# A change to a kernel

A Trainium2 kernel in raw Bass. Each change is traced through the code before it is run; then its result is given, and at the end why.

## The inputs

From the reference program:

~~~python
D_MODEL = 2048
BATCH = 1
SEQ = 256
DEPTH = 1
D_MIX = D_MODEL
SB_HEAD_DIM = 64
SB_WIDTH = D_MIX // 4
SB_HEADS = SB_WIDTH // SB_HEAD_DIM
SSM_WIDTH = D_MIX // 4
SSM_GROUP_CH = 16
SSM_GROUPS = SSM_WIDTH // SSM_GROUP_CH
SSM_STATE = 64
DIFF_WIDTH = D_MIX - SB_WIDTH - SSM_WIDTH
DIFF_HEAD_DIM = 64
DIFF_V_DIM = 2 * DIFF_HEAD_DIM
DIFF_HEADS = DIFF_WIDTH // DIFF_V_DIM
IN_COLS = 3 * SB_WIDTH + SSM_WIDTH + 3 * DIFF_WIDTH
N_GROUPS = 4
EXPERTS_PER_GROUP = 8
N_EXPERTS = N_GROUPS * EXPERTS_PER_GROUP
TOP_K_IN_GROUP = 2
D_EXPERT = D_MODEL // 4
Q_BLOCK = 128
EPS = 1e-6
kernel_name = 'hybrid_sb_s5_diffattn_hmoe'
~~~

The reference program's inputs, by name, type and shape:

~~~text
x: float32 [1, 256, 2048]
norm_mix_g: float32 [1, 2048]
w_in: float32 [1, 2048, 5120]
sb_norm_g: float32 [1, 512]
ssm_lam_re: float32 [1, 32, 64]
ssm_lam_im: float32 [1, 32, 64]
ssm_b_re: float32 [1, 32, 64, 16]
ssm_b_im: float32 [1, 32, 64, 16]
ssm_c_re: float32 [1, 32, 16, 64]
ssm_c_im: float32 [1, 32, 16, 64]
ssm_d: float32 [1, 32, 16]
ssm_log_dt: float32 [1, 32]
ssm_w_glu: float32 [1, 512, 512]
ssm_b_glu: float32 [1, 512]
ssm_norm_g: float32 [1, 512]
diff_lq1: float32 [1, 64]
diff_lk1: float32 [1, 64]
diff_lq2: float32 [1, 64]
diff_lk2: float32 [1, 64]
diff_subln_g: float32 [1, 128]
w_out: float32 [1, 2048, 2048]
norm_ffn_g: float32 [1, 2048]
router_group_w: float32 [1, 2048, 4]
router_group_b: float32 [1, 4]
router_expert_w: float32 [1, 4, 2048, 8]
router_expert_b: float32 [1, 4, 8]
expert_w1: float32 [1, 32, 2048, 512]
expert_w3: float32 [1, 32, 2048, 512]
expert_w2: float32 [1, 32, 512, 2048]
final_norm_g: float32 [2048]
~~~

## The kernel

This version passes the check below. Parts that the changes do not touch are left out, as marked.

~~~python
import concourse.bass as bass
from concourse import mybir
from contextlib import ExitStack
import math
D = 2048
T = 256
P = 128
TB = T // P
DC = D // P
SBW = D // 4
SBH = SBW // 64
SSW = D // 4
SG, SN, SC = SSW // 16, 64, 16
ST = SG * SN // P
DFH = (D - SBW - SSW) // 128
IN_COLS = 3 * SBW + SSW + 3 * (D - SBW - SSW)
NG, EPG = 4, 8
NE = NG * EPG
# ... lines 19 to 22 left out
QSCALE = 64 ** -0.5
NEG = -1e30
UW = 4096
# ... lines 26 to 38 left out
BLOCKS = ([("u", 0, 3 * SBW)] + [("sbq", 0, 0), ("sbk", 0, SBW), ("sbv", 0, 2 * SBW)]
          + [(k, i, 3 * SBW + SSW + o * (D - SBW - SSW) + 512 * i)
             for i in range(2) for o, k in enumerate(("dfq", "dfk", "dfv"))])
NB = len(BLOCKS)
# ... lines 43 to 46 left out
UNITS_A = 2 * NB + len(OUT_UNITS)
# ... lines 48 to 52 left out
DF_SUMS = 22
def rows_out(n):
# ... lines 55 to 60 stand in the diff
P_GLU = Y_STEP[-1] + 3
P_SB = P_GLU + 4
# ... lines 63 to 65 left out
def build(nc, x, norm_mix_g, w_in, sb_norm_g, lam_re, lam_im, b_re, b_im, c_re, c_im, ssm_d, log_dt,
          w_glu, b_glu, ssm_norm_g, lq1, lk1, lq2, lk2, subln_g, w_out, norm_ffn_g,
          rg_w, rg_b, re_w, re_b, e_w1, e_w3, e_w2, final_g, out):
    F = mybir.dt.float32
# ... lines 70 to 76 left out
    with ctx:
        def sb(name, shape, dt=F):
            return ctx.enter_context(nc.sbuf_tensor(name, shape, dt))
        def sem(name):
            return ctx.enter_context(nc.semaphore(name))
        ring4_at = -(-nc.sbuf_base // 32) * 32
        ring4 = sb("ring4", [P, 4 * UW])
        reg_e = sb("reg_e", [P, 2 * UW])
# ... lines 85 to 88 left out
        reg_y = sb("reg_y", [P, DC * T])
        R = mybir.dt.float32r
        act_hi = nc.alloc_sbuf_tensor_at("act_hi", [P, DC, T], R, offset=reg_t_at)
        act_x = ring4[:, 2 * UW:3 * UW].rearrange("p (c t) -> p c t", t=T)
# ... lines 93 to 116 left out
        def v3(ap, b):
            return ap.rearrange("p (a b) -> p a b", b=b)
        xt = v3(reg_x[:, :], D)
        h_T = v3(reg_y[:, :], T)
# ... lines 121 to 127 stand in the diff
        s_ab = reg_d[:, 0:2048].rearrange("p (k r j t) -> p k r j t", k=2, r=2, t=T)
        s_v = reg_d[:, 2048:3072].rearrange("p (r j t) -> p r j t", r=2, t=T)
# ... lines 130 to 136 left out
        sq = v3(reg_s[:, 0:1024], T)
        sk = v3(reg_s[:, 1024:2048], T)
        sv = v3(reg_s[:, 3072:4096], 512)
        dq = v3(reg_d[:, 0:2048], T)
        dk = v3(reg_d[:, 2048:4096], T)
        dv = v3(reg_d[:, 6144:8192], 1024)
# ... lines 143 to 155 left out
        ident = sb("ident", [P, P])
        ones = sb("ones", [P, P])
# ... lines 158 to 168 left out
        prow = sb("prow", [DC, 4, P])
        pcol = sb("pcol", [P, 64])
        g_mix, g_ffn = pcol[:, 0:16], pcol[:, 16:32]
        g_sb, g_ssm, b_gl, d_sk = (pcol[:, 32 + 4 * i:36 + 4 * i] for i in range(4))
        g_df = pcol[:, 48:49]
        spar = reg_s[0:ST, 1024:1024 + 3 * P].rearrange("p (k n) -> p k n", n=P)
        sw = sb("sw", [P, 24, ST])
        scol = sw[:, 19:24, :]
        dt2 = sb("dt2", [ST, 2])
# ... lines 178 to 181 left out
        rmsc = sb("rmsc", [P, 16])
# ... lines 183 to 185 left out
        g_rows = sb("g_rows", [P, DC])
        g_slot = lamv[:, 3, 0:2 * QG].rearrange("p (q k) -> p q k", k=2)
        rg = lamv[:, 2, 0:4 * QG].rearrange("p (b q k) -> p b q k", b=2, k=2)
        psb = [ctx.enter_context(nc.psum_tensor(f"ps{i}", [P, 512], F)) for i in range(4)]
        ps45 = ctx.enter_context(nc.psum_tensor("ps45", [P, 1024], F))
        psb += [ps45[:, 0:512], ps45[:, 512:1024]]
        psb += [ctx.enter_context(nc.psum_tensor(f"ps{i}", [P, 512], F)) for i in (6, 7)]
# ... lines 193 to 198 stand in the diff
        row_hi = sem("row_hi")
        row_lo = sem("row_lo")
        row_used = sem("row_used")
# ... lines 202 to 205 left out
        lam_in = sem("lam_in")
        par_in = sem("par_in")
# ... lines 208 to 215 left out
        cst = sem("cst")
# ... lines 217 to 221 left out
        eps_set = sem("eps_set")
        w0_in = sem("w0_in")
# ... lines 224 to 229 stand in the diff
        x_lo = sem("x_lo")
        tr_done = sem("tr_done")
        tr_evac = sem("tr_evac")
        pT_done = sem("pT_done")
# ... lines 234 to 245 stand in the diff
        s_scan = sem("s_scan")
        s_out = sem("s_out")
# ... lines 248 to 274 left out
        d_y = sem("d_y")
        lam_sum = sem("lam_sum")
        lam_exp = sem("lam_exp")
        h_add = sem("h_add")
# ... lines 279 to 378 left out
        w2_v = e_w2.rearrange("l e (p h c) n -> p (l e) h c n", h=2, p=P)
        @block.sync
# ... lines 381 to 395 stand in the diff
                    for d in range(2):
                        sp.dma_start(cn[:, :, d, :], cv).then_inc(c_in, 16)
                for i, r in enumerate((lq1, lk1, lq2, lk2)):
                    sp.dma_start(lamv[:, i, :], r.broadcast_to([P, 64])).then_inc(lq_in, 16)
# ... lines 400 to 403 left out
                sp.dma_start(g_rows[:, :], norm_ffn_g.rearrange("l (p c) -> p (l c)", p=P)).then_inc(gr_in, 16)
                sp.dma_start(rbias[:, 0:NG], rg_b.broadcast_to([P, NG])).then_inc(rw_in, 16)
                sp.dma_start(rbias[:, NG:], re_b.rearrange("l g e -> l (g e)").broadcast_to([P, NE])).then_inc(rw_in, 16)
            for n in range(UNITS_A):
                s = n % SLOTS_A
                if n < 2 * NB:
                    c0 = BLOCKS[n // 2][2]
                    src = w_in_u[:, 8 * (n % 2):8 * (n % 2) + 8, c0:c0 + 512]
                else:
                    (c0, o), (c1, o1) = OUT_UNITS[n - 2 * NB][0], OUT_UNITS[n - 2 * NB][-1]
                    src = w_out_u[:, c0:c1 + 1, 512 * o:512 * o1 + 512]
                if n >= SLOTS_A:
                    if 8 * (n - SLOTS_A + 1) <= R0:
                        sp.wait_ge(row_used, 8 * (n - SLOTS_A + 1))
# ... lines 418 to 420 left out
                if n == 0:
                    sp.dma_start(dst[:, 0:4, :], src[:, 0:4, :]).then_inc(w0_in, 16)
                    sp.dma_start(dst[:, 4:8, :], src[:, 4:8, :]).then_inc(ring_in[s], 16)
                else:
                    sp.dma_start(dst, src).then_inc(ring_in[s], 16)
                if n == 1:
                    later_parameters()
                if n == 12:
                    sp.wait_ge(sy_used, ST)
                    for b in range(TB):
                        sp.dma_start(xt[:, b, :], x_v[:, b, :]).then_inc(x2_in, 16)
            def item(n_, e):
                for k in range(6):
# ... lines 434 to 436 left out
                    src = w[:, ds(e, 1), k % 2, :, :]
                    sp.dma_start(unit(s) if k < 4 else unit2(s), src.rearrange("p e c n -> p (e c) n")).then_inc(ring_in[s], 16)
# ... lines 439 to 443 left out
            for k in range(6):
                s = slot_of(k)
                sp.wait_ge(slot_free, n_ * 6 + k + 1)
                src = (w1_v, w3_v, w2_v)[k // 2][:, NE - 1, k % 2, :, :]
                if k == 3:
                    for i in range(2):
                        c4 = slice(4 * i, 4 * i + 4)
                        sp.dma_start(unit(s)[:, c4, :], src[:, c4, :]).then_inc(tail_up[i], 16)
                elif k == 5:
                    for i in range(2):
                        w = slice(1024 * i, 1024 * i + 1024)
                        sp.dma_start(unit2(s)[:, :, w], src[:, :, w]).then_inc(tail_dn[i], 16)
                else:
                    sp.dma_start(unit(s) if k < 4 else unit2(s), src).then_inc(ring_in[s], 16)
# ... lines 458 to 462 left out
            sp.dma_start(fg, final_g.unsqueeze(0).broadcast_to([P, D])).then_inc(fg_in, 16)
# ... lines 464 to 470 left out
        def _(g):
            n = [0]
            def link(ins):
                n[0] += 1
                ins.then_inc(gchain, 1)
                g.wait_ge(gchain, n[0])
# ... lines 477 to 480 left out
            pick_ident.then_inc(cst, 1)
# ... lines 482 to 498 left out
            G.tensor_copy(iota_s[:, :], iota_i).then_inc(cst, 1)
# ... lines 500 to 517 left out
            def x_low(chunks):
                for c in chunks:
                    g.wait_ge(row_used, R0 - DC + X_ORDER.index(c) + 1)
                    G.tensor_tensor(act_lo[:, c, :], act_x[:, c, :], act_hi[:, c, :], ALU.subtract).then_inc(x_lo, 1)
# ... lines 522 to 538 left out
                item_landed(g.value_load(ids[0:1, ds(i_, 1)], min_val=0, max_val=NE - 1))
        @block.scalar
# ... lines 541 to 546 stand in the diff
            a.wait_ge(x_in[0], 16)
# ... lines 548 to 559 stand in the diff
                    i = row[0]
                    u, c = i // 8, i % 8
                    if c == 0:
                        a.wait_ge(ring_in[u % SLOTS_A], 16 * (u // SLOTS_A + 1))
                    if i - R0 >= BUFS:
                        a.wait_ge(row_used, i - BUFS + 1)
                    A.activation(w_hi[:, i % BUFS, :], unit(u % SLOTS_A)[:, c, :], cp).then_inc(row_hi, 1)
                    row[0] += 1
# ... lines 568 to 590 stand in the diff
            for i in range(2):
                A.activation(bT[:, :, i:4:2, :], at[2 + i][:, :].rearrange("p (k q n) -> p k q n", k=2, n=P), cp).then_inc(bT_evac, 1)
            def decay(p):
# ... lines 594 to 598 left out
                for i in range(2):
                    j = 2 * p + i
                    last = A.activation(s_rr[p % 2][:, i, 1:T], ones[:, 0:1].broadcast_to([P, T - 1]), cp, scale=scol[:, 0, j:j + 1])
                last.then_inc(s_decay, 1)
# ... lines 603 to 609 stand in the diff
            for p in range(2, 5):
                decay(p)
            evac(2)
            for p in range(5, ST // 2):
                decay(p)
            evac(3)
            highs(rows_done(Y_STEP[-1]))
            a.wait_ge(s_state, ST // 2)
            a.dma_start(glu_w[:, :, :], w_glu.rearrange("l (c p) n -> p (l c) n", p=P)).then_inc(glu_in, 16)
            for q in range(4):
                a.wait_ge(sy_evac, q + 1)
                A.activation(uT[:, q, :], uT[:, q, :], ACT.Gelu_apprx_tanh).then_inc(gelu_s, 1)
# ... lines 622 to 632 left out
            A.activation(rstd_t, at[2][:, 0:T], ACT.Sqrt, scale=1.0 / SSW, bias=lam_s[:, 6:7]).then_inc(nrt, 1)
            for hp in range(SBH // 2):
                p = P_SB + 3 * hp
                highs(rows_done(p))
                a.wait_ge(z_done, hp + 1)
                for k in range(2):
                    A.activation(sp_a[:, k, :], at[k][:, 0:384], ACT.Abs).then_inc(z_abs, 1)
                a.wait_ge(z_abs, 6 * hp + 2)
                if hp == 0:
                    a.wait_ge(nrt, 1)
                A.activation(sp_e[:, :, :], sp_a[:, :, :], ACT.Exp, scale=-1.0).then_inc(z_abs, 2)
                a.wait_ge(z_abs, 6 * hp + 4)
                A.activation(sp_a[:, :, :], sp_e[:, :, :], ACT.Ln, bias=1.0).then_inc(z_abs, 2)
                highs(rows_done(p + 2))
                a.wait_ge(z_cum, hp + 1)
                if hp:
                    a.wait_ge(sbo_done, hp)
# ... lines 650 to 653 left out
                a.wait_ge(sbo_done, hp + 1)
                A.activation(yT[:, hp, :], at[2][:, 0:T], cp).then_inc(sbo_evac, 1)
# ... lines 656 to 663 left out
            A.activation(rstd_t, at[3][:, 0:T], ACT.Sqrt, scale=1.0 / SBW, bias=lam_s[:, 6:7]).then_inc(nrt, 1)
# ... lines 665 to 673 left out
            def df_copy(h):
                a.wait_ge(d_pv, h + 1)
                A.activation(yT[:, 8 + h, :], at[3][:, (h % 2) * T:(h % 2) * T + T], cp).then_inc(d_y, 1)
            def df_squares(k):
                a.wait_ge(d_y, 4 * k + 4)
# ... lines 679 to 685 left out
            def y_high(k):
                a.wait_ge(row_used, 16 * (NB - 1) + 4 * k + 4)
                a.wait_ge(ny, (2, 1, 3, 4)[k])
                A.activation(act_hi[:, 4 * k:4 * k + 4, :], yT[:, 4 * k:4 * k + 4, :], cp).then_inc(y_hi, 1)
# ... lines 690 to 716 left out
            def h_squares(k):
                a.wait_ge(h_add, TB * (k + 1))
# ... lines 719 to 724 left out
            def h_high(k):
                for b in range(TB):
                    A.activation(h_hi[:, b, :, 32 * k:32 * k + 32], h_columns(b, k), cp).then_inc(hp_hi, 1)
            def h_evac(n_):
                a.wait_ge(tr_done, DC // 2 + n_ + 1)
# ... lines 730 to 753 left out
            A.activation(ident_r[:, :], ident[:, :], cp).then_inc(id_r, 1)
            a.wait_ge(h_rs, 1)
            A.activation(rmsc[:, 4:6], rmsc[:, 2:4], ACT.Sqrt).then_inc(achain, 1)
            a.wait_ge(rt_m, 1)
            A.activation(r_ex, r_xg, ACT.Exp).then_inc(rt_e, 1)
            def a_silu(n_):
                a.wait_ge(e_hT, n_ + 1)
                a.wait_ge(e_h, n_ + 1)
                A.activation(hs, psb[2][:, 0:256], ACT.Silu).then_inc(e_silu, 1)
            def a_up(g_, n_, q):
# ... lines 764 to 766 left out
                A.activation(v3(a1, P), psb[0][:, :].rearrange("p (q f) -> p f q", f=EC), cp,
                             scale=g_slot[:, q, 0:1]).then_inc(e_a1, 1)
            def a_down(i_, n_, q):
                a.wait_ge(e_dn, n_ + 1)
                a.wait_ge(e_comb, i_ * 8 + 1)
                for k in range(4):
                    if k == 2:
                        a.wait_ge(slot_free, used(n_, 6))
                    A.activation(y_hi_t[64 * q:64 * q + 64, 512 * k:512 * k + 512],
                                 psb[3 + k // 2][64 * (k % 2):64 * (k % 2) + 64, :], cp).then_inc(e_yhi, 1)
# ... lines 777 to 795 left out
            A.activation(hs, psb[2][:, 0:256], ACT.Silu).then_inc(e_silu, 1)
# ... lines 797 to 800 left out
            for c in range(4):
                A.activation(psb[FIN_BANK[1, c]][:, :], xt[:, 1, 512 * c:512 * c + 512], cp).then_inc(f_resa, 1)
            a_down(i_last, n_last, QE - 1)
            for b in (1, 0):
# ... lines 805 to 810 left out
                A.activation(rmsc[:, 4 + b:5 + b], rmsc[:, 2 + b:3 + b], ACT.Sqrt).then_inc(f_rt, 1)
        @block.vector
        def _(v):
            V = nc.vector
            n = [0]
            def link(ins):
                n[0] += 1
                ins.then_inc(vchain, 1)
                v.wait_ge(vchain, n[0])
            MAGIC = 1.5 * 2.0 ** 23
            def exp_rows(dst, src, k, f, t, kint):
                link(V.tensor_scalar(dst, src, -87.0, 88.0, ALU.max, ALU.min))
                src = dst
                link(V.tensor_scalar(t, src, 1.0 / math.log(2.0), MAGIC, ALU.mult, ALU.add))
                link(V.tensor_scalar(k, t, MAGIC, -126.0, ALU.subtract, ALU.max))
                link(V.tensor_scalar(k, k, 127.0, None, ALU.min))
                link(V.scalar_tensor_tensor(f, k, -0.693359375, src, ALU.mult, ALU.add))
                link(V.scalar_tensor_tensor(f, k, 2.12194440054690583e-4, f, ALU.mult, ALU.add))
                link(V.tensor_scalar(t, f, 1.0 / 5040, None, ALU.mult))
                for c in (1.0 / 720, 1.0 / 120, 1.0 / 24, 1.0 / 6, 0.5, 1.0):
                    link(V.scalar_tensor_tensor(t, t, c, f, ALU.add, ALU.mult))
# ... lines 832 to 837 stand in the diff
                                   accum_out=rmsc[:, 15:16]).then_inc(xsum, 1)
# ... lines 839 to 844 stand in the diff
            v.wait_ge(cst, 1)
# ... lines 846 to 862 stand in the diff
            link(V.tensor_tensor(R(2), R(0), R(16), ALU.mult))
            link(V.tensor_tensor(R(3), R(1), R(16), ALU.mult))
# ... lines 865 to 917 left out
            def c_gains():
# ... lines 919 to 925 left out
                for o, (f0, f1, op, sg) in enumerate(((fre, fim, ALU.subtract, 1.0), (fim, fre, ALU.add, -1.0))):
# ... lines 927 to 929 left out
                    for h in range(2):
                        last = V.tensor_scalar(crT[:, o, :, 16 * h:16 * h + 16], tc1[:, :, 16 * h:16 * h + 16],
# ... lines 932 to 937 stand in the diff
            now, nxt = (R(0), R(1)), (R(2), R(3))
# ... lines 939 to 944 stand in the diff
                    t1, t2, t3, t4 = (reg_d[:, 1024 * i:1024 * i + 1024].rearrange("p (j t) -> p j t", j=ST)[:, :, 0:w_] for i in range(4))
# ... lines 946 to 995 left out
            def s_skip(q):
                v.wait_ge(sy_used, 4 * q + 4)
                V.scalar_tensor_tensor(uT[:, q, :], uT[:, q, :], d_sk[:, q:q + 1], at[2 + q % 2][:, 0:T],
                                       ALU.mult, ALU.add).then_inc(sy_evac, 1)
            for p in range(ST // 2):
# ... lines 1001 to 1006 stand in the diff
            last = V.tensor_tensor(uT[:, :, :], uT[:, :, :], glu_s[:, :, :], ALU.mult)
            last.then_inc(glu_y, 1)
# ... lines 1009 to 1017 left out
            for i in range(2):
                link(V.tensor_tensor(lamv[:, 2 * i, :], lamv[:, 2 * i, :], lamv[:, 2 * i + 1, :], ALU.mult))
# ... lines 1020 to 1025 stand in the diff
                for k in range(2):
                    last = V.scalar_tensor_tensor(sp_t[:, k, :], at[k][:, 0:384], 0.0, sp_a[:, k, :], ALU.max, ALU.add)
# ... lines 1028 to 1066 left out
                w = slice(4 * k, 4 * k + 4)
                V.tensor_tensor(act_lo[:, w, :], yT[:, w, :], act_hi[:, w, :], ALU.subtract).then_inc(y_lo, 1)
# ... lines 1069 to 1074 stand in the diff
            y_low(1)
            df_norm(2, 2).then_inc(ny, 1)
            for h in range(4, DFH):
# ... lines 1078 to 1093 left out
            for k in range(4):
                v.wait_ge(row_used, rows_out((5, 5, 6, 8)[k]))
                for b in range(TB):
                    w = slice(512 * k, 512 * k + 512)
                    V.tensor_tensor(xt[:, b, w], out_bank(k, b)[:, :], xt[:, b, w], ALU.add).then_inc(h_add, 1)
                if k:
                    h_low(k - 1)
            v.wait_ge(tr_done, DC)
# ... lines 1102 to 1107 left out
            V.tensor_scalar(rmsc[:, 2:4], rmsc[:, 8:10], 1.0 / D, EPS, ALU.mult, ALU.add).then_inc(h_rs, 1)
# ... lines 1109 to 1111 left out
            V.reciprocal(rmsc[:, 10:12], rmsc[:, 4:6]).then_inc(h_rs, 1)
# ... lines 1113 to 1223 left out
            def v_gather(g_, nq, banks=BANKS, ms=range(DC // 2)):
                w = nq * SLOT
                for m in ms:
                    v.wait_ge(e_gath, g_ * 8 + m + 1)
                    V.tensor_tensor(xeT[m // 4][:, 2 * (m % 4):2 * (m % 4) + 2, 0:w],
                                    v3(psb[banks[m % 3]][:, :], QG * SLOT)[:, :, 0:w],
                                    g_rows[:, 2 * m:2 * m + 2].unsqueeze(2).broadcast_to([P, 2, w]), ALU.mult).then_inc(e_gev, 1)
            def v_gates(g_):
                v.wait_ge(e_gs, g_ + 1)
                V.tensor_copy(lamv[:, 3, 0:2 * QG], psb[7][:, 0:2 * QG]).then_inc(e_gsev, 1)
# ... lines 1234 to 1239 left out
            def v_hidden(n_):
                v.wait_ge(e_silu, n_ + 1)
                V.tensor_tensor(hT[:, :, :], v3(psb[2][:, 256:512], SLOT), v3(hs, SLOT), ALU.mult).then_inc(e_h, 1)
# ... lines 1243 to 1248 left out
            def v_add(i_, ks):
                for k in ks:
# ... lines 1251 to 1253 left out
                    V.tensor_tensor(xt[:, b, w], psb[6 + k % 2][:, :], xt[:, b, w], ALU.add).then_inc(e_acc, 1)
            def v_turned(i_):
                v.wait_ge(e_st, i_ + 1)
                V.tensor_copy(selT[:, :], psb[5][:, 0:T]).then_inc(e_stev, 1)
# ... lines 1258 to 1322 left out
            def v_residual(c):
                V.tensor_copy(psb[FIN_BANK[0, c]][:, :], xt[:, 0, 512 * c:512 * c + 512]).then_inc(f_resv, 1)
# ... lines 1325 to 1336 left out
            def f_mean(b):
                v.wait_ge(f_sq, 2 - b)
                link(V.reduce_sum(rmsc[:, 12 + b:13 + b], fin[:, 4 * b:4 * b + 4], axis=AX))
                V.tensor_scalar(rmsc[:, 2 + b:3 + b], rmsc[:, 12 + b:13 + b], 1.0 / D, EPS, ALU.mult, ALU.add).then_inc(f_rs, 1)
            def f_factor(b):
                v.wait_ge(f_rt, 2 - b)
                V.reciprocal(rmsc[:, 6 + b:7 + b], rmsc[:, 4 + b:5 + b]).then_inc(f_rs, 1)
# ... lines 1344 to 1358 left out
        def _(pe):
            M = nc.tensor.matmul
            TR = nc.tensor.transpose
            pe.wait_ge(cst, 1)
            def x_transposes(m, b):
                for k2 in range(2):
                    c = 2 * m + k2
                    last = TR(psb[m][:, k2 * T + b * P:k2 * T + b * P + P], xt[:, b, c * P:(c + 1) * P], ident[:, :])
# ... lines 1367 to 1371 left out
            for m in range(3):
                x_transposes(m, 1).then_inc(tr_done, 1)
# ... lines 1374 to 1406 stand in the diff
            row = [R0]
            def products(out, lhs, rhs, first, last_):
                for i, (p, q) in enumerate(((0, 0), (0, 1), (1, 0))):
# ... lines 1410 to 1416 left out
            def native_row(n_, cc, banks):
                u = 2 * n_ + cc // 8
                if u == 0 and cc == 0:
                    pe.wait_ge(w0_in, 16)
# ... lines 1421 to 1427 stand in the diff
                        last = M(banks[b][:, :], act_x[:, cc, b * P:(b + 1) * P], w, start=cc == 0, stop=cc == DC - 1,
                                 skip_group_check=True)
                else:
                    for ct in range(4):
                        last = M(banks[ct // 2][:, (ct % 2) * T:(ct % 2) * T + T], w[:, ct * P:(ct + 1) * P], act_x[:, cc, :],
                                 start=cc == 0 and ct % 2 == 0, stop=cc == DC - 1, skip_group_check=True)
                return last
            def project(part):
                n_ = part // 8
# ... lines 1437 to 1443 stand in the diff
                        native_row(n_, cc, banks).then_inc(row_used, 1)
                        continue
                    w = next_row()
                    if 16 * n_ + cc < R0 + DC:
                        pe.wait_ge(x_lo, X_ORDER.index(cc) + 1)
                    x_ = act_hi[:, cc, :], act_lo[:, cc, :]
                    if kind in ("sbv", "dfv"):
                        for b in range(TB):
                            last = products(banks[b][:, :], [t[:, b * P:(b + 1) * P] for t in x_], w, cc == 0, cc == DC - 1)
                    else:
                        for ct in range(4):
                            last = products(banks[ct // 2][:, (ct % 2) * T:(ct % 2) * T + T], [t[:, ct * P:(ct + 1) * P] for t in w], x_,
                                            cc == 0 and ct % 2 == 0, cc == DC - 1)
                    last.then_inc(row_used, 1)
# ... lines 1458 to 1464 stand in the diff
                for k in range(2):
                    for j in (2 * pair, 2 * pair + 1):
                        rows = slice(32 * (j % 4), 32 * (j % 4) + 32)
                        ins = M(at[j % 2][:, k * T:(k + 1) * T], bT[rows, k, j // 4, :], uT[rows, j // 4, :], start=True, stop=True)
# ... lines 1469 to 1482 left out
            def glu():
                pe.wait_ge(glu_in, 16)
                pe.wait_ge(gelu_s, 4)
                for co in range(4):
                    for c in range(4):
                        last = M(at[co // 2][:, (co % 2) * T:(co % 2) * T + T], glu_w[:, c, co * P:(co + 1) * P], uT[:, c, :],
                                 start=c == 0, stop=c == 3)
                    last.then_inc(glu_done, 1)
            def sums4(n_, bank):
                pe.wait_ge(nsq, n_)
                for q in range(4):
                    last = M(bank[:, 0:T], ones[:, :], nrm_sq[:, q, :], start=q == 0, stop=q == 3)
# ... lines 1495 to 1501 stand in the diff
                rows = [slice(64 * k, 64 * k + 64) for k in range(2)]
                for k in range(2):
                    M(at[k][:, 0:T], sk[rows[k], hp, 0:P], sq[rows[k], hp, :], start=True, stop=True, skip_group_check=True)
                for k in range(2):
                    M(at[k][:, T:T + P], sk[rows[k], hp, P:T], sq[rows[k], hp, P:T], start=False, stop=True, skip_group_check=True)
# ... lines 1507 to 1510 left out
            def sb_cum(hp):
                pe.wait_ge(z_sp, hp + 1)
# ... lines 1513 to 1518 left out
            def sb_out(hp):
                pe.wait_ge(z_w, hp + 1)
                if hp:
                    pe.wait_ge(sbo_evac, hp)
                else:
                    pe.wait_ge(nrt, 1)
                for k in range(2):
                    h = 2 * hp + k
                    o = at[2][64 * k:64 * k + 64, :]
                    M(o[:, 0:T], sv[:, 0, 64 * h:64 * h + 64], sb_w[:, k, 0:T], start=True, stop=True)
                    last = M(o[:, P:T], sv[:, 1, 64 * h:64 * h + 64], sb_w[:, k, T:T + P], start=False, stop=True, skip_group_check=True)
# ... lines 1530 to 1539 stand in the diff
                rows = [slice(64 * r, 64 * r + 64) for r in range(2)]
                for r in range(2):
                    M(df_p0[r], dq[rows[r], h, 0:P], dk[rows[r], h, 0:P], start=True, stop=False, skip_group_check=True)
                for r in range(2):
                    M(df_p1[r], dq[rows[r], h, P:T], dk[rows[r], h, :], start=False, stop=False, skip_group_check=True)
# ... lines 1545 to 1548 left out
            def df_tr(h):
# ... lines 1550 to 1552 left out
                for k in range(3):
                    last = TR(at[2][:, k * P:(k + 1) * P], df_a[:, k * P:(k + 1) * P], ident[:, :])
                last.then_inc(d_tr, 1)
# ... lines 1556 to 1562 stand in the diff
                M(o, dv[:, 0, h * P:(h + 1) * P], df_aT[:, 0:T], start=True, stop=True)
                M(o[:, P:T], dv[:, 1, h * P:(h + 1) * P], df_aT[:, T:T + P], start=False, stop=True,
                  skip_group_check=True).then_inc(d_pv, 1)
            def df_sums(k):
                pe.wait_ge(nsq, 3 + k)
                pe.wait_ge(d_a, 4 * k + 4)
                for i in range(2):
# ... lines 1570 to 1575 stand in the diff
                steps[P_BT + k // 2].append((b_transpose, k))
            for k in range(ST // 2):
                steps[S_STEP[k]].append((s_in, k))
                steps[Y_STEP[k]].append((s_y, k))
            steps[P_GLU].append((glu,))
            steps[P_SB].append((sums4, 1, at[2]))
            for hp in range(SBH // 2):
# ... lines 1583 to 1587 left out
            for h in range(4):
# ... lines 1589 to 1591 left out
                steps[p + 3].append((df_out, h))
            steps[P_DFN].append((df_sums, 0))
            for part in range(8 * NB):
                project(part)
                for f, *args in steps[part]:
                    f(*args)
            def out_rows(n_, which=range(8)):
# ... lines 1599 to 1605 stand in the diff
                        pe.sem_inc(slot_free, 1)
                    for b in range(TB):
                        last = products(out_bank(o, b)[:, :], [t[:, cc, b * P:(b + 1) * P] for t in (act_hi, act_lo)], w,
                                        cc == 0, cc == DC - 1)
                    last.then_inc(row_used, 1)
# ... lines 1611 to 1625 left out
            def h_transpose(k):
                pe.wait_ge(h_add, TB * (k + 1))
                for m in (2 * k, 2 * k + 1):
# ... lines 1629 to 1634 left out
                    last.then_inc(tr_done, 1)
# ... lines 1636 to 1655 left out
            pe.wait_ge(row_used, ROWS)
# ... lines 1657 to 1699 left out
            def up(n_, q, m, halves):
                for half in halves:
                    s = landed(n_, 2 * m + half)
                    for c in range(8):
                        cc = 8 * half + c
# ... lines 1705 to 1731 left out
            def combine(i_, ks):
                for k in ks:
# ... lines 1734 to 1738 left out
                    M(psb[6 + k % 2][:, :], selT[:, b * P:b * P + P], y_lo_t[:, w], start=False, stop=True).then_inc(e_comb, 1)
# ... lines 1740 to 1873 left out
def kernel(**inputs):
# ... lines 1875 to 1880 left out
    for name in _INS:
        a = _np.ascontiguousarray(inputs[name])
        arrays[f"in_{name}_dram"] = a
        args.append(nc.dram_tensor(f"in_{name}_dram", a.shape, _mybir.dt.from_np(a.dtype), kind="ExternalInput").ap())
    for i, (shape, dtype) in enumerate(_OUTS):
        dt = _mybir.dt.from_np(_np.dtype(dtype))
        args.append(nc.dram_tensor(f"out_{i}_dram", shape, dt, kind="ExternalOutput").ap())
# ... lines 1888 to 1891 left out
~~~

## The check

Each version is built for the chip and then run in the instruction-level simulator with its race detector on. The run must end, and the outputs must be finite and agree with the reference within bounds. A version can fail by a data race, a semaphore race, a deadlock, NaN or inf, wrong values, a read of memory that it has not written, or a refusal by the build. The simulator fills memory that was never written with NaN and refuses most reads of bytes that still belong to an earlier tile.

## Change 1, to the kernel above

~~~diff
--- before.py
+++ after.py
@@ -55,6 +55,7 @@
     return 8 * (2 * NB + n)
 R0 = 72
 X_ORDER = [(R0 + i) % DC for i in range(DC)]
+P_RMS = 2
 P_BT = 4
 S_STEP = [9] + [15 + 27 * k // 10 for k in range(ST // 2 - 1)]
 Y_STEP = [17 + (27 * k + 9) // 10 for k in range(ST // 2)]
@@ -121,7 +122,8 @@
         yT = v3(reg_y[:, :], T)
         x_sqr = v3(reg_y[:, :], D)
         rms_d = v3(reg_y[:, 0:2 * P], P)
-        rms_b = reg_y[:, 2 * P:2 * P + T]
+        rms_b0 = reg_y[:, 2 * P:2 * P + T]
+        rms_b = reg_e[:, 7936:7936 + T]
         uT = yT[:, 4:8, :]
         ph = reg_e[:, :].rearrange("p (k j t) -> p k j t", k=2, t=T)
         bT = reg_x[:, 0:1024].rearrange("p (k q n) -> p k q n", k=2, n=P)
@@ -193,6 +195,12 @@
         pj, at = psb[0:4], psb[4:8]
         df_p0 = [at[r][:, 0:P] for r in range(2)]
         df_p1 = [at[r][:, P:3 * P] for r in range(2)]
+        V_BLOCKS = [n_ for n_, blk in enumerate(BLOCKS) if blk[0] in ("u", "dfq", "dfk")]
+        def evacuated(n_):
+            of_v = n_ in V_BLOCKS
+            return (pv_evac if of_v else pj_evac), sum((m in V_BLOCKS) == of_v for m in range(n_ + 1))
+        def x_ready(c):
+            return (tr_evac_v, tr_evac_a)[c // 2 % 2], 2 * (c // 4) + c % 2 + 1
         def out_bank(o, b):
             return (pj[b], pj[2 + b], at[2 + b], pj[b])[o]
         ring_in = [sem(f"ring_in{i}") for i in range(SLOTS_B)]
@@ -224,6 +232,7 @@
         rms_diag = sem("rms_diag")
         rms_mm = sem("rms_mm")
         tr_evac_v = sem("tr_evac_v")
+        tr_evac_a = sem("tr_evac_a")
         rms_row = sem("rms_row")
         rstd_s = sem("rstd_s")
         x_hi = sem("x_hi")
@@ -234,12 +243,13 @@
         pT_evac = sem("pT_evac")
         sp_done = sem("sp_done")
         sp_read = sem("sp_read")
-        sT_done = sem("sT_done")
         bT_done = sem("bT_done")
         bT_evac = sem("bT_evac")
         cT_done = sem("cT_done")
         c_ready = sem("c_ready")
         pj_evac = sem("pj_evac")
+        pv_evac = sem("pv_evac")
+        sb_scaled = sem("sb_scaled")
         bu_done = sem("bu_done")
         s_prod = sem("s_prod")
         s_rot = sem("s_rot")
@@ -381,15 +391,6 @@
         def _(sp):
             for b in range(TB):
                 sp.dma_start(xt[:, b, :], x_v[:, b, :]).then_inc(x_in[b], 16)
-            sp.dma_start(spar[:, 0, :], lam_re.rearrange("l (j h) n -> (l j) (h n)", h=2)).then_inc(lam_in, 16)
-            sp.dma_start(spar[:, 1, :], lam_im.rearrange("l (j h) n -> (l j) (h n)", h=2)).then_inc(lam_in, 16)
-            sp.dma_start(dt2[:, :], log_dt.rearrange("l (j h) -> (l j) h", h=2)).then_inc(lam_in, 16)
-            sp.dma_start(prow[:, 0, :], norm_mix_g.rearrange("l (c p) -> (l c) p", p=P)).then_inc(par_in, 16)
-            sp.dma_start(prow[:, 1, :], norm_ffn_g.rearrange("l (c p) -> (l c) p", p=P)).then_inc(par_in, 16)
-            for i, r in enumerate((sb_norm_g, ssm_norm_g, b_glu)):
-                sp.dma_start(prow[4 * i:4 * i + 4, 2, :], r.rearrange("l (c p) -> (l c) p", p=P)).then_inc(par_in, 16)
-            sp.dma_start(prow[12:16, 2, :], ssm_d.rearrange("l (q g) c -> (l q) (g c)", q=4)).then_inc(par_in, 16)
-            sp.dma_start(prow[0:1, 3, :], subln_g).then_inc(par_in, 16)
             def later_parameters():
                 for k, (cn, c) in enumerate(((cnat, c_re), (cnat2, c_im))):
                     cv = c.rearrange("l (q g) c n -> (l g c) q n", q=4)
@@ -541,6 +542,15 @@
         def _(a):
             A = nc.scalar
             cp = ACT.Copy
+            a.dma_start(spar[:, 0, :], lam_re.rearrange("l (j h) n -> (l j) (h n)", h=2)).then_inc(lam_in, 16)
+            a.dma_start(spar[:, 1, :], lam_im.rearrange("l (j h) n -> (l j) (h n)", h=2)).then_inc(lam_in, 16)
+            a.dma_start(dt2[:, :], log_dt.rearrange("l (j h) -> (l j) h", h=2)).then_inc(lam_in, 16)
+            a.dma_start(prow[:, 0, :], norm_mix_g.rearrange("l (c p) -> (l c) p", p=P)).then_inc(par_in, 16)
+            a.dma_start(prow[:, 1, :], norm_ffn_g.rearrange("l (c p) -> (l c) p", p=P)).then_inc(par_in, 16)
+            for i, r in enumerate((sb_norm_g, ssm_norm_g, b_glu)):
+                a.dma_start(prow[4 * i:4 * i + 4, 2, :], r.rearrange("l (c p) -> (l c) p", p=P)).then_inc(par_in, 16)
+            a.dma_start(prow[12:16, 2, :], ssm_d.rearrange("l (q g) c -> (l q) (g c)", q=4)).then_inc(par_in, 16)
+            a.dma_start(prow[0:1, 3, :], subln_g).then_inc(par_in, 16)
             half = D // 2
             a.wait_ge(eps_set, 1)
             A.activation(dfc[:, 0, 0:1], lam_s[:, 6:7], ACT.Sqrt)
@@ -548,12 +558,18 @@
             A.activation(x_sqr[:, 0, :], xt[:, 0, :], ACT.Square, accum_out=rmsc[:, 0:1]).then_inc(xsum, 1)
             a.wait_ge(x_in[1], 16)
             A.activation(x_sqr[:, 1, 0:half], xt[:, 1, 0:half], ACT.Square, accum_out=rmsc[:, 14:15]).then_inc(xsum, 1)
+            a.wait_ge(pT_done, 1)
+            A.activation(pcol[:, 0:49], at[2][:, 0:49], cp).then_inc(pT_evac, 1)
+            a.wait_ge(pT_evac, 1)
+            for c in range(DC):
+                if c // 2 % 2:
+                    a.wait_ge(tr_done, c // 2 + 1)
+                    A.activation(act_x[:, c, :], psb[c // 2][:, (c % 2) * T:(c % 2) * T + T], cp,
+                                 scale=g_mix[:, c:c + 1]).then_inc(tr_evac_a, 1)
             a.wait_ge(rstd_s, 1)
             A.activation(rmsc[:, 4:6], rmsc[:, 2:4], ACT.Sqrt).then_inc(achain, 1)
-            a.wait_ge(pT_done, 1)
-            A.activation(pcol[:, 0:49], at[2][:, 0:49], cp).then_inc(pT_evac, 1)
             a.wait_ge(rms_mm, 1)
-            A.activation(rms_b, at[3][:, T:2 * T], cp).then_inc(rms_row, 1)
+            A.activation(rms_b0, at[3][:, T:2 * T], cp).then_inc(rms_row, 1)
             row = [R0]
             def highs(done):
                 while row[0] < min(done + BUFS, ROWS):
@@ -568,23 +584,22 @@
             def evac(n_):
                 kind, i, _c = BLOCKS[n_]
                 highs(16 * (n_ + 1))
+                if n_ in V_BLOCKS:
+                    return
                 a.wait_ge(row_used, 16 * (n_ + 1))
                 for k in range(2):
                     src = pj[2 * (n_ % 2) + k]
-                    if kind == "u":
-                        last = A.activation(uT[:, 2 * k:2 * k + 2, :], v3(src[:, :], T), cp)
-                    elif kind in ("sbq", "dfq"):
-                        q = sq if kind == "sbq" else dq
-                        last = A.activation(q[:, 4 * i + 2 * k:4 * i + 2 * k + 2, :], v3(src[:, :], T), cp, scale=QSCALE)
-                    elif kind in ("sbk", "dfk"):
-                        kt = sk if kind == "sbk" else dk
-                        last = A.activation(kt[:, 4 * i + 2 * k:4 * i + 2 * k + 2, :], v3(src[:, :], T), cp)
+                    rms = rmsc[:, 6 + k:7 + k]
+                    if kind == "sbq":
+                        last = A.activation(sq[:, 2 * k:2 * k + 2, :], v3(src[:, :], T), cp, scale=QSCALE)
+                    elif kind == "sbk":
+                        last = A.activation(sk[:, 2 * k:2 * k + 2, :], v3(src[:, :], T), cp)
                     elif kind == "sbv":
-                        last = A.activation(sv[:, k, :], src[:, :], cp)
+                        a.wait_ge(rstd_s, 2)
+                        last = A.activation(sv[:, k, :], src[:, :], cp, scale=rms)
                     else:
-                        last = A.activation(dv[:, k, 512 * i:512 * i + 512], src[:, :], cp)
+                        last = A.activation(dv[:, k, 512 * i:512 * i + 512], src[:, :], cp, scale=rms)
                 last.then_inc(pj_evac, 1)
-            evac(0)
             a.wait_ge(tr_done, DC // 2)
             a.wait_ge(xsum, 3)
             a.wait_ge(bT_done, 8)
@@ -603,7 +618,8 @@
             decay(0)
             decay(1)
             evac(1)
-            a.wait_ge(tr_evac_v, DC)
+            a.wait_ge(tr_evac_v, DC // 2)
+            a.wait_ge(tr_evac_a, DC // 2)
             for k in range(4):
                 last = A.activation(act_hi[:, 4 * k:4 * k + 4, :], act_x[:, 4 * k:4 * k + 4, :], cp)
             last.then_inc(x_hi, 1)
@@ -832,6 +848,9 @@
                 link(V.tensor_scalar(kint, k, 127.0, 2.0 ** 23, ALU.add, ALU.mult))
                 link(V.scalar_tensor_tensor(dst, t, 1.0, kint.bitcast(F), ALU.add, ALU.mult))
             V.memset(lam_s[:, 6:7], EPS).then_inc(eps_set, 1)
+            v.wait_ge(lam_in, 16 * 3)
+            V.tensor_copy(spar[:, 2, :].rearrange("p (h n) -> p h n", h=2),
+                          dt2[:, :].unsqueeze(2).broadcast_to([ST, 2, 64])).then_inc(sp_done, 1)
             v.wait_ge(x_in[1], 16)
             half = D // 2
             V.scalar_tensor_tensor(x_sqr[:, 1, half:], xt[:, 1, half:], 1.0, xt[:, 1, half:], ALU.mult, ALU.mult,
@@ -839,6 +858,14 @@
             v.wait_ge(xsum, 3)
             link(V.tensor_tensor(rmsc[:, 1:2], rmsc[:, 14:15], rmsc[:, 15:16], ALU.add))
             V.tensor_scalar(rmsc[:, 2:4], rmsc[:, 0:2], 1.0 / D, EPS, ALU.mult, ALU.add).then_inc(rstd_s, 1)
+            v.wait_ge(pT_done, 1)
+            V.tensor_copy(sw[:, 0:3, :], at[3][:, 64:64 + 3 * ST].rearrange("p (k j) -> p k j", j=ST)).then_inc(sp_read, 1)
+            v.wait_ge(pT_evac, 1)
+            for c in range(DC):
+                if c // 2 % 2 == 0:
+                    v.wait_ge(tr_done, c // 2 + 1)
+                    V.tensor_scalar(act_x[:, c, :], psb[c // 2][:, (c % 2) * T:(c % 2) * T + T], g_mix[:, c:c + 1], None,
+                                    ALU.mult).then_inc(tr_evac_v, 1)
             v.wait_ge(achain, 1)
             V.reciprocal(rmsc[:, 6:8], rmsc[:, 4:6]).then_inc(rstd_s, 1)
             v.wait_ge(rstd_s, 2)
@@ -846,17 +873,6 @@
             for b in range(TB):
                 last = V.tensor_scalar(rms_d[:, b, :], ident[:, :], rmsc[:, 6 + b:7 + b], None, ALU.mult)
             last.then_inc(rms_diag, 1)
-            v.wait_ge(lam_in, 16 * 3)
-            V.tensor_copy(spar[:, 2, :].rearrange("p (h n) -> p h n", h=2),
-                          dt2[:, :].unsqueeze(2).broadcast_to([ST, 2, 64])).then_inc(sp_done, 1)
-            v.wait_ge(sT_done, 1)
-            V.tensor_copy(sw[:, 0:3, :], at[2][:, 64:64 + 3 * ST].rearrange("p (k j) -> p k j", j=ST)).then_inc(sp_read, 1)
-            v.wait_ge(pT_evac, 1)
-            v.wait_ge(rms_row, 1)
-            for c in range(DC):
-                v.wait_ge(tr_done, c // 2 + 1)
-                V.scalar_tensor_tensor(act_x[:, c, :], psb[c // 2][:, (c % 2) * T:(c % 2) * T + T], g_mix[:, c:c + 1], rms_b,
-                                       ALU.mult, ALU.mult).then_inc(tr_evac_v, 1)
             v.wait_ge(sp_read, 1)
             R = lambda i: sw[:, i, :]
             exp_rows(R(16), R(2), R(5), R(6), R(7), ki[:, :])
@@ -932,6 +948,19 @@
                                                cmask[:, h:h + 1], sg, ALU.mult, ALU.mult)
                     last.then_inc(c_ready, 1)
                     v.wait_ge(c_ready, o + 1)
+            def v_evac(n_):
+                kind, i, _c = BLOCKS[n_]
+                v.wait_ge(row_used, 16 * (n_ + 1))
+                rms = (rms_b0 if kind == "u" else rms_b).unsqueeze(1).broadcast_to([P, 2, T])
+                for k in range(2):
+                    src = v3(pj[2 * (n_ % 2) + k][:, :], T)
+                    if kind == "u":
+                        last = V.tensor_tensor(uT[:, 2 * k:2 * k + 2, :], src, rms, ALU.mult)
+                    elif kind == "dfq":
+                        last = V.scalar_tensor_tensor(dq[:, 4 * i + 2 * k:4 * i + 2 * k + 2, :], src, QSCALE, rms, ALU.mult, ALU.mult)
+                    else:
+                        last = V.tensor_tensor(dk[:, 4 * i + 2 * k:4 * i + 2 * k + 2, :], src, rms, ALU.mult)
+                last.then_inc(pv_evac, 1)
             v.wait_ge(k_zero, 1)
             link(V.tensor_copy(sw[:, 0:2, :], scol[:, 1:3, :]))
             w_ = 1
@@ -939,6 +968,8 @@
             while w_ < T:
                 if w_ == 64:
                     c_gains()
+                    v.wait_ge(rms_row, 1)
+                    v_evac(0)
                 pr, pi = (t.unsqueeze(2).broadcast_to([P, ST, w_]) for t in now)
                 er, ei = ph[:, 0, :, 0:w_], ph[:, 1, :, 0:w_]
                 if w_ < 128:
@@ -1001,6 +1032,12 @@
                 s_pair(p)
                 if p >= 3 and p % 2 == 1:
                     s_skip(p // 2 - 1)
+            link(V.tensor_copy(rms_b, rms_b0))
+            v_evac(4)
+            v.wait_ge(pj_evac, 2)
+            rms4 = rms_b.unsqueeze(1).broadcast_to([P, 4, T])
+            V.tensor_tensor(sq, sq, rms4, ALU.mult)
+            V.tensor_tensor(sk, sk, rms4, ALU.mult).then_inc(sb_scaled, 1)
             s_skip(3)
             for q in range(4):
                 v.wait_ge(glu_sig, q + 1)
@@ -1020,6 +1057,8 @@
                 last = V.reduce_sum(lam_s[:, i:i + 1], lamv[:, 2 * i, :], axis=AX)
             last.then_inc(lam_sum, 1)
             for hp in range(SBH // 2):
+                if hp == 2:
+                    v_evac(5)
                 v.wait_ge(z_abs, 6 * hp + 6)
                 if hp:
                     v.wait_ge(z_cum, hp)
@@ -1069,6 +1108,9 @@
             for h in range(4):
                 df_max(h)
                 df_diff(h)
+                if h == 1:
+                    v_evac(7)
+            v_evac(8)
             v.wait_ge(nrt, 3)
             df_norm(0, 2)
             y_low(0)
@@ -1374,33 +1416,35 @@
             pe.wait_ge(par_in, 16 * 7)
             for i in range(3):
                 TR(at[2][:, 16 * i:16 * i + 16], prow[:, i, :], ident[0:16, 0:16])
-            TR(at[2][:, 48:49], prow[0:1, 3, :], ident[0:1, 0:1]).then_inc(pT_done, 1)
-            pe.wait_ge(cst, 2)
-            pe.wait_ge(rms_diag, 1)
-            M(at[3][:, T:2 * T], ones[:, :], rms_d.rearrange("p b t -> p (b t)"), start=True, stop=True).then_inc(rms_mm, 1)
+            TR(at[2][:, 48:49], prow[0:1, 3, :], ident[0:1, 0:1])
             pe.wait_ge(sp_done, 1)
-            pe.wait_ge(pT_evac, 1)
             for i in range(3):
-                last = TR(at[2][:, 64 + 16 * i:80 + 16 * i], spar[:, i, :], ident[0:16, 0:16])
-            last.then_inc(sT_done, 1)
+                last = TR(at[3][:, 64 + 16 * i:80 + 16 * i], spar[:, i, :], ident[0:16, 0:16])
+            last.then_inc(pT_done, 1)
             for m in range(3, 6):
                 x_transposes(m, 1).then_inc(tr_done, 1)
-            pe.wait_ge(sp_read, 1)
+            pe.wait_ge(pT_evac, 1)
             x_transposes(6, 0)
             x_transposes(6, 1).then_inc(tr_done, 1)
-            pe.wait_ge(rms_row, 1)
+            pe.wait_ge(sp_read, 1)
             x_transposes(7, 0)
             x_transposes(7, 1).then_inc(tr_done, 1)
+            def rms_rows():
+                pe.wait_ge(cst, 2)
+                pe.wait_ge(rms_diag, 1)
+                pe.wait_ge(tr_evac_a, DC // 2)
+                M(at[3][:, T:2 * T], ones[:, :], rms_d.rearrange("p b t -> p (b t)"), start=True, stop=True).then_inc(rms_mm, 1)
             def b_transpose(n_):
                 if n_ == 0:
                     pe.wait_ge(b_in, 16 * 4)
+                    pe.wait_ge(rms_row, 1)
                 k, q = n_ // 4, n_ % 4
                 TR(at[2 + n_ % 2][:, P * (n_ // 2):P * (n_ // 2) + P], bnat[:, k, 4 * q:4 * q + 4, :].rearrange("p a c -> p (a c)"), ident[:, :]).then_inc(bT_done, 1)
             def c_transpose(k):
                 if k == 0:
                     pe.wait_ge(c_in, 16 * 4)
-                    pe.wait_ge(tr_evac_v, DC)
-                    pe.wait_ge(sp_read, 1)
+                    pe.wait_ge(tr_evac_v, DC // 2)
+                    pe.wait_ge(tr_evac_a, DC // 2)
                 for q in range(4):
                     last = TR(at[k][:, P * q:P * q + P], (cnat, cnat2)[k][:, q, :, :].rearrange("p d n -> p (d n)"), ident[:, :])
                 last.then_inc(cT_done, 1)
@@ -1421,7 +1465,7 @@
                 if cc % 8 == (0 if u else 4):
                     pe.wait_ge(ring_in[u % SLOTS_A], 16 * (u // SLOTS_A + 1))
                 if n_ == 0:
-                    pe.wait_ge(tr_evac_v, max(cc + 1, 4))
+                    pe.wait_ge(*x_ready(cc))
                 w = unit(u % SLOTS_A)[:, cc % 8, :]
                 if BLOCKS[n_][0] == "sbv":
                     for b in range(TB):
@@ -1437,7 +1481,7 @@
                 kind = BLOCKS[n_][0]
                 if part % 8 == 0:
                     if n_ >= 2:
-                        pe.wait_ge(pj_evac, n_ - 1)
+                        pe.wait_ge(*evacuated(n_ - 2))
                 banks = pj[2 * (n_ % 2):2 * (n_ % 2) + 2]
                 for cc in (2 * (part % 8), 2 * (part % 8) + 1):
                     if 16 * n_ + cc < R0:
@@ -1458,7 +1502,7 @@
             def s_in(pair):
                 if pair == 0:
                     pe.wait_ge(bT_evac, 2)
-                    pe.wait_ge(pj_evac, 1)
+                    pe.wait_ge(*evacuated(0))
                     pe.wait_ge(c_ready, 2)
                 else:
                     pe.wait_ge(s_prod, pair)
@@ -1495,7 +1539,8 @@
                 last.then_inc(nsum, 1)
             def sb_scores(hp):
                 if hp == 0:
-                    pe.wait_ge(pj_evac, 4)
+                    pe.wait_ge(sb_scaled, 1)
+                    pe.wait_ge(*evacuated(3))
                     pe.wait_ge(glu_sig, 4)
                 else:
                     pe.wait_ge(z_w, hp)
@@ -1530,10 +1575,11 @@
                 last.then_inc(sbo_done, 1)
             def df_scores(h):
                 if h == 0:
-                    pe.wait_ge(pj_evac, 7)
+                    pe.wait_ge(*evacuated(5))
+                    pe.wait_ge(*evacuated(6))
                     pe.wait_ge(nrt, 2)
                 if h == 4:
-                    pe.wait_ge(pj_evac, NB - 1)
+                    pe.wait_ge(*evacuated(8))
                     pe.wait_ge(nrt, 3)
                 if h:
                     pe.wait_ge(d_a, h)
@@ -1556,7 +1602,7 @@
             def df_out(h):
                 pe.wait_ge(d_aT, h + 1)
                 if h == 4:
-                    pe.wait_ge(pj_evac, NB)
+                    pe.wait_ge(*evacuated(9))
                 if h:
                     pe.wait_ge(d_y, h)
                 o = at[3][:, (h % 2) * T:(h % 2) * T + T]
@@ -1570,6 +1616,7 @@
                     last = M(at[i][:, :], ones[:, :], df_sq[:, 512 * i:512 * i + 512], start=True, stop=True)
                 last.then_inc(nsum, 1)
             steps = [[] for _i in range(8 * NB)]
+            steps[P_RMS].append((rms_rows,))
             for k in range(2):
                 steps[3 + k].append((c_transpose, k))
             for k in range(8):
@@ -1599,7 +1646,7 @@
                 for i in which:
                     cc, o = OUT_UNITS[n_][i]
                     if cc == 0:
-                        pe.wait_ge(*((pj_evac, NB - 1), (pj_evac, NB), (d_y, DFH), (h_add, 2))[o])
+                        pe.wait_ge(*(evacuated(8), evacuated(9), (d_y, DFH), (h_add, 2))[o])
                     w = next_row()
                     pe.wait_ge(y_lo, cc // 4 + 1)
                     if n_ >= len(OUT_UNITS) - SLOTS_A and i == 7:
~~~

### Trace

**1. Hunks in order.**
- `P_RMS = 2`: a new step slot for PE.
- `rms_b0` keeps reg_y 512:768; `rms_b` becomes reg_e 7936:8192.
- `V_BLOCKS`, `evacuated`, `x_ready`: wait helpers over `pv_evac`/`pj_evac` and `tr_evac_v`/`tr_evac_a`.
- Semaphores `tr_evac_a`, `pv_evac`, `sb_scaled` added; `sT_done` removed.
- Parameter DMAs move from the sync queue to the scalar queue.
- ACT: `pcol` copy moved up, odd-bank chunks of `act_x` evacuated by ACT, `rms_b0` written, `evac` restricted to blocks 1, 2, 3, 6, 9, with rms scale for the v blocks.
- V: dt copy moved up, even-bank chunks evacuated without rms, `v_evac` for blocks 0, 4, 5, 7, 8, and sq/sk scaled in place.
- PE: lambda transposes into at[3], `rms_rows` at step 2, waits rewritten, among them `max(cc + 1, 4)` replaced by `x_ready(cc)`.

**2. Parameter DMAs.** Seven still increment `par_in` (4 + 3: two gains, three in the loop, ssm_d, subln = 7), matching `pe.wait_ge(par_in, 16 * 7)`. Three increment `lam_in`, matching `16 * 3`. The scalar queue can issue DMAs. The counts hold.

**3. Parameter transposes.** PE writes at[2] 0:49 and at[3] 64:112, then increments `pT_done` on the last transpose. PE results land in program order, so one increment covers both. ACT reads at[2] and V reads at[3], which are different banks (psb[6], psb[7]). `x_transposes(6, …)` follows `pT_evac`, and `x_transposes(7, …)` follows `sp_read`. spar[:, 2] is written by V before `sp_done`; spar rows 0 and 1 come from DMAs that V awaited before `sp_done`. This is ordered.

**4. Chunk counts.** `x_ready(c)`: c=0 gives (v, 1), c=1 (v, 2), c=2 (a, 1), c=3 (a, 2), c=4 (v, 3), c=7 (a, 4), c=15 (a, 8). V handles c = 0, 1, 4, 5, 8, 9, 12, 13 and ACT handles 2, 3, 6, 7, 10, 11, 14, 15. Each value names exactly the increment of that chunk, so data availability in act_x is right.

**5. What else did the old wait protect?** The old wait, `max(cc + 1, 4)`, held the first matmul until four chunks were out. Chunk c sits in `psb[c // 2][:, (c % 2) * T:…]`, so chunks 0 and 1 are in psb[0] and chunks 2 and 3 in psb[1]. Block 0 has `banks = pj[0:2]`, which is psb[0] and psb[1] (`pj, at = psb[0:4], psb[4:8]`). Block 0 is kind "u", so `native_row(0, 0, banks)` runs the ct loop:
- ct=0 writes psb[0] 0:256
- ct=1 writes psb[0] 256:512
- ct=2 writes psb[1] 0:256
- ct=3 writes psb[1] 256:512

All four are issued at cc=0, after `pe.wait_ge(w0_in, 16)` and `pe.wait_ge(tr_evac_v, 1)`.

With `tr_evac_v` at 1, only chunk 0 is known to be out. V's read of chunk 1, psb[0] 256:512, is the next V instruction and increments to 2. ACT's reads of chunks 2 and 3 in psb[1] increment `tr_evac_a` to 1 and 2. Neither is awaited.

**6. Does another wait order them?** PE's path from the last transpose of x to `project(0)` is printed. It waits on `pT_evac` 1, then `sp_read` 1, then does the m=7 transposes, then defines functions and starts the part loop. ACT increments `pT_evac` before its chunk loop, and V increments `sp_read` before its own. Both point at times before the evacuation.

`rms_rows`, which waits `tr_evac_a` 8, runs at step 2, after parts 0 to 2 were projected. `project` waits on `evacuated(n_ - 2)` only for n_ ≥ 2. `w0_in` comes from the first half of the unit-0 load, and the branch `if n >= SLOTS_A` skips any gating for n=0. No edge from ACT chunk 2 or 3, or V chunk 1, reaches the cc=0 matmuls. At cc=1 the wait is `tr_evac_v` 2, and only cc=2 first waits for ACT; both are after the four writes.

So the ct=1 matmul writes psb[0] 256:512 against V's read of the same bytes, and ct=2, 3 write psb[1] against ACT's reads. The Trainium skill's PSUM page says that a TensorE write and a VectorE or ScalarE read on one bank and quadrant must be kept apart by a semaphore, and that the chip does not arbitrate. This is an unordered pair on identical memory.

**7. Remaining banks.** Block 1 writes psb[2], psb[3] (chunks 4 to 7); block 0's cc=7 wait (`tr_evac_a` 4) and cc=5 wait (`tr_evac_v` 4) come earlier. `rms_mm` writes at[3] 256:512 = psb[7], whose chunks 14 and 15 are ACT's and covered by `tr_evac_a` 8. `b_transpose` uses psb[6], psb[7] behind `rms_row`, which follows `rms_diag`, issued by V after all its chunks. `c_transpose` waits for both. Only the block 0 start is open.

**8. Block evacuation counts.** `evacuated`: 0→pv 1, 1→pj 1, 2→pj 2, 3→pj 3, 4→pv 2, 5→pv 3, 6→pj 4, 7→pv 4, 8→pv 5, 9→pj 5. V's call order 0, 4, 5, 7, 8 and ACT's order agree. `v_evac(0)` at w_=64 waits for row 16 and `rms_row`; PE needs it first in `s_in(0)` at step 9, after step 7 ended block 0 and steps 3 and 4 fed `c_gains`. No cycle appears there.

**9. `v_evac(4)` against ACT.** V waits for `row_used` 80 before `s_skip(3)`. ACT waits for `sy_evac` 4 after `highs(rows_done(36))`, so rows 78 and 79 must already be cast. `BUFS` and `rows_done` are left out, so whether that reaches row 79 cannot be settled. It would come later than step 5 anyway.

**10. rms_b and scaling.** reg_e 7936:8192 is ph[:, 1, 15, :]; the copy follows the s_pair loop on V. Later tenants of reg_e, and uses of reg_y 512:768 during the scan, are in left-out lines. sq and sk have shape [128, 4, 256] against rms4 [128, 4, 256], and `pj_evac` 2 covers both blocks. The v blocks take rmsc columns 6 and 7 after `rstd_s` 2. The algebra is consistent.

**11. Weighing.** The step 5 pair is unordered on every schedule and comes at the very first projection row; the other open points are later and rest on unseen lines. The race detector should report PE writing psb[0]/psb[1] against the V or ACT evacuation reads. Wrong values could follow from it, but the race would be met first. The forecast is a data race.

Verdict before the run: it fails with a data race (chance of passing: 5 in 100).

### Result

The version failed with a data race.

~~~text
PsumBankConflict: PSUM bank conflict (core 0): PE WRITE(ps0) and the earlier DVE READ(ps0) both use PSUM bank 0, partitions 0-31, and nothing orders them: the earlier instruction is DVE instruction #8 and engine PE is only synchronized with DVE instructions through #7.
Prior Instruction I-1683 : DVE TensorScalarPtr wait:S[tr_done]>=1 out=[dt.float32@ring4_set+8448:[[16384, 128], [1, 256]]] in=[dt.float32@ps0_set+256:[[512, 128], [1, 256]], dt.float32@pcol_set+1:[[64, 128], [1, 1]]] op0=AluOpType.mult reverse0=False op1=AluOpType.bypass reverse1=False apply_transpose=False is_tensor_scalar_addr=False is_scalar_tensor_tensor=False is_tensor_tensor_scan=False negate_second_output=False  update:S[tr_evac_v]++1
Current Instruction I-3349 :  PE Matmult wait:S[tr_evac_v]>=1 out=[dt.float32@ps0_set:[[512, 128], [1, 256]]] in=[dt.float32@ring4_set+8192:[[16384, 128], [1, 256]], dt.float32@ring4_set:[[16384, 128], [1, 128]]] start_tensor_calc=True stop_tensor_calc=False tile_size=(128, 128) tile_position=(0, 0) 
~~~

## Trying a fix

Step 5 found it. I-3349 is its first `cc=0` matmul, on `ps0`, passed by `tr_evac_v` at 1; I-1683, DVE instruction #8, is the chunk 1 read at `ps0` offset 256. PE knew DVE only through #7. The same start leaves ACT's chunks 2 and 3 in `psb[1]` open.

~~~diff
--- before.py
+++ after.py
@@ -1466,5 +1466,9 @@
                     pe.wait_ge(ring_in[u % SLOTS_A], 16 * (u // SLOTS_A + 1))
                 if n_ == 0:
-                    pe.wait_ge(*x_ready(cc))
+                    if cc == 0:
+                        pe.wait_ge(*x_ready(1))
+                        pe.wait_ge(*x_ready(3))
+                    else:
+                        pe.wait_ge(*x_ready(cc))
                 w = unit(u % SLOTS_A)[:, cc % 8, :]
                 if BLOCKS[n_][0] == "sbv":
~~~

At `cc == 0` PE now waits for `tr_evac_v` 2 and `tr_evac_a` 2, so all four reads of `psb[0]` and `psb[1]` precede its first write. No cycle arises: both evacuations need only transposes and `pT_evac`, which PE supplied earlier. The remaining risk was hidden by the first fault: `v_evac(4)` before `s_skip(3)` needs row 79 cast, which rests on unseen `BUFS`, and the new home of `rms_b` in `reg_e` rests on unseen tenants. Passing is somewhat more likely than not. Chance of passing: 62 in 100.

The patched version deadlocked.

~~~text
DeadlockException: Deadlock detected!
simulate(): machine quiescent with 25 timeline(s) still parked — deadlock:
  core 0 I-103: parked on SemWait { wait: SyncWait { sync_type: semaphore, id: 107, ant_name: Some("row_lo"), wait_mode: sem_ge_imm, wait_value: Some(8), wait_reg: None }, receive_overhead_ns: 0 }
  core 0 I-2080: parked on SemWait { wait: SyncWait { sync_type: semaphore, id: 108, ant_name: Some("row_used"), wait_mode: sem_ge_imm, wait_value: Some(80), wait_reg: None }, receive_overhead_ns: 7 }
  core 0 I-2081: parked on DeviceAcquire { device: Engine { engine: DVE, component: WAIT_STAGE }, role: OTHER, parts: DeviceParts { mask: 65535, mode: 0 } }
  core 0 I-2083: parked on DeviceAcquire { device: Engine { engine: DVE, component: WAIT_STAGE }, role: OTHER, parts: DeviceParts { mask: 65535, mode: 0 } }
[cut]
~~~

### A second try, on top of the first

The first fault is gone: the run passed row 0 of block 0 and met a second fault that the race hid. I-2080, a DVE wait, wants `row_used` 80, which is `v_evac(4)`: 16 * (4 + 1). The change put it before `s_skip(3)`. ACT has cast rows only for `rows_done(Y_STEP[-1])`, step 36, plus `BUFS`, then waits in the gelu loop for `sy_evac` 4, which `s_skip(3)` gives. I-103's wait for `row_lo` 8 fits: `R0` is 72, so the eighth such row is row 79, likely not cast. Thus V waits for row 79, row 79 for ACT, and ACT for V. The list is cut after DVE's queued I-2083. `s_skip(3)` needs only `sy_used` 16 from step 36, so it belongs before `v_evac(4)`; more buffers would cost space. `v_evac(5)`, `v_evac(7)` and `v_evac(8)` stay: no such cycle is printed.

~~~diff
--- before.py
+++ after.py
@@ -1033,4 +1033,5 @@
                 if p >= 3 and p % 2 == 1:
                     s_skip(p // 2 - 1)
+            s_skip(3)
             link(V.tensor_copy(rms_b, rms_b0))
             v_evac(4)
@@ -1039,5 +1040,4 @@
             V.tensor_tensor(sq, sq, rms4, ALU.mult)
             V.tensor_tensor(sk, sk, rms4, ALU.mult).then_inc(sb_scaled, 1)
-            s_skip(3)
             for q in range(4):
                 v.wait_ge(glu_sig, q + 1)
~~~

`s_skip(3)` now raises `sy_evac` to 4 first, so ACT leaves the gelu loop and likely casts through row 79 before it waits for `glu_done`, since PE projects part 39 before `glu`. V then gets `row_used` 80. All counts stay. The risks are later: `v_evac(7)` and `v_evac(8)` wait for rows 128 and 144 amid left-out attention steps, and the `reg_e` tenants near `rms_b` are unseen. Passing is slightly more likely than not. Chance of passing: 60 in 100.

The patched version passed the check.

The last run confirms both repairs together: the start of block 0 is ordered, and the wait cycle is gone. The patched version was not run on a chip. It gives up starting the first matmul while three chunk reads are pending. The first forecast's "need only transposes and `pT_evac`" is false: V's loop also follows `xsum` 3 and `pT_done`. Nor does PE supply `pT_evac`: ACT gives it, after PE's `pT_done`. How far `highs` casts rests on left-out lines.

## Why change 1 failed

The rule goes by bank and partitions, so disjoint columns do not help. Before the change `max(cc + 1, 4)` protected these lines: V evacuated every chunk in order, and a count of 4 emptied both banks of block 0. With two readers, the wait must cover the reads of both; as each has its own semaphore here, PE waits on both.

The second fault's rule: an engine must not wait for progress that depends on a signal it gives only later in its own program. Before the change, ACT did the evacuation of block 4, and no printed line of V waited for `row_used` ahead of `s_skip(3)`.

A chip can be harmed by the first fault (not run). The Trainium skill's PSUM page says that a TensorE write and a VectorE read on one bank and quadrant at the same time raise `PSUM_COLLISION`, disjoint columns included, and colliding reads mostly get wrong data. The early overwrite of chunk 1 would also lose data.

The trace in hindsight. The forecast of a data race was right. Step 5 decided it by asking what else the old wait protected, and step 6 excluded other edges.

Step 1 is false in "rms_b0 keeps reg_y 512:768": with P = 128 and T = 256, `reg_y[:, 2 * P:2 * P + T]` is 256:512. Step 10 repeats it in "uses of reg_y 512:768". The slip does not touch the finding.

Steps 5 and 6 stress the ct = 1 write on identical bytes; that hazard is real, but the reported pair is the earlier ct = 0 write in the same bank.

Step 9 named the doubt that became the second fault. It left open, on `BUFS` and `rows_done`, whether row 79 would be cast; the deadlock, and its end once `s_skip(3)` came first, fit that it was not. Step 7's "Only the block 0 start is open" holds for the bank orders it checks. Step 10 also rested on unseen uses of reg_e and reg_y, where the patched version met no fault.

To carry over. When a wait on a count is narrowed to the one chunk a matmul reads, also check that it still covers every pending read of the PSUM banks the matmul writes, bank by bank and for each reading engine. When work moves to another engine, check that its new wait does not stand ahead of a signal which that wait itself needs.
